# A change to a kernel

A Trainium2 kernel in Tile for eight cores. Each change is traced through the code before it is run; then its result is given, and at the end why.

## The inputs

From the reference program:

~~~python
D_MODEL = 2048
BATCH = 1
SEQ = 256
DEPTH = 1
CHUNK = 64
M_WIDTH = D_MODEL // 2
R_WIDTH = D_MODEL - M_WIDTH
M_HEADS = 4
M_HEAD_DIM = M_WIDTH // M_HEADS
R_BLOCKS = 8
R_BLOCK_DIM = R_WIDTH // R_BLOCKS
CONV_WIDTH = 4
LRU_C = 8.0
N_GROUPS = 4
EXPERTS_PER_GROUP = 8
N_EXPERTS = N_GROUPS * EXPERTS_PER_GROUP
TOP_K = 2
D_EXPERT = D_MODEL // 4
MOE_BLOCK = 128
EPS = 1e-6
IN_SPLITS = [M_WIDTH, M_WIDTH, M_WIDTH, M_WIDTH, M_HEADS, M_HEADS, R_WIDTH, R_WIDTH]
IN_WIDTH = sum(IN_SPLITS)
kernel_name = 'hybrid_mlstm_rglru_hmoe_block'
_first_inputs = setup_float32
_narrow_inputs = setup_float32
~~~

The reference program's inputs, by name, type and shape, before any split over the cores:

~~~text
x: bfloat16 [1, 256, 2048]
c: bfloat16 [1, 2048]
w_ada: bfloat16 [1, 2048, 12288]
b_ada: bfloat16 [1, 12288]
w_in: bfloat16 [1, 2048, 6152]
b_gates: bfloat16 [1, 8]
conv_qk: bfloat16 [1, 4, 2048]
mh_norm_g: bfloat16 [1, 1024]
lru_conv_w: bfloat16 [1, 4, 1024]
lru_conv_b: bfloat16 [1, 1024]
w_lru_a: bfloat16 [1, 8, 128, 128]
b_lru_a: bfloat16 [1, 1024]
w_lru_x: bfloat16 [1, 8, 128, 128]
b_lru_x: bfloat16 [1, 1024]
lru_lambda: bfloat16 [1, 1024]
lru_norm_g: bfloat16 [1, 1024]
w_out: bfloat16 [1, 2048, 2048]
w_group: bfloat16 [1, 2048, 4]
b_group: bfloat16 [1, 4]
w_router: bfloat16 [1, 2048, 32]
b_router: bfloat16 [1, 32]
w_e_gate: bfloat16 [1, 32, 2048, 512]
w_e_up: bfloat16 [1, 32, 2048, 512]
w_e_down: bfloat16 [1, 32, 512, 2048]
final_g: bfloat16 [2048]
~~~

## The kernel

This version passes the check below. Parts that the changes do not touch are left out, as marked.

~~~python
import numpy as np
from contextlib import ExitStack
from concourse import bass, mybir
BF = mybir.dt.bfloat16
F32 = mybir.dt.float32
I32 = mybir.dt.int32
OP = mybir.AluOpType
AF = mybir.ActivationFunctionType
AX = mybir.AxisListType
A4 = ("core_a", "core_b")
A8 = ("core_a", "core_b", "hbm")
ALL = [list(range(8))]
EPS = 1e-6
LN64 = 4.1588830833596715
def input_shard_spec():
    return {
        "mh_norm_g": (None, A4),
        "lru_conv_w": (None, None, A4),
        "lru_conv_b": (None, A4),
        "b_lru_a": (None, A4),
        "b_lru_x": (None, A4),
        "lru_lambda": (None, A4),
# ... lines 23 to 30 left out
def kernel(tc, ins, outs):
    nc = tc.nc
    V, S, G, T, Y = nc.vector, nc.scalar, nc.gpsimd, nc.tensor, nc.sync
    tab = np.zeros((8, 16), np.float32)
    for r in range(8):
        tab[r, r] = 1.0
        tab[r, 8 + r // 2] = 1.0
    sel_tab = nc.inline_tensor(tab)
    pid = nc.partition_id()
    h4 = pid // 2
    par = pid % 2
    with tc.sbuf_pool(name="cst", bufs=1) as cst, tc.sbuf_pool(name="wring", bufs=11) as wring, \
            tc.sbuf_pool(name="big", bufs=3) as big, tc.sbuf_pool(name="sm", bufs=2) as sm, \
            tc.psum_pool(name="pa", bufs=4) as pa, tc.psum_pool(name="pb", bufs=4) as pb:
        def bank(pool=pb):
            return pool.tile([128, 512], F32, name="bank")
        def wtile():
            return wring.tile([128, 4096], BF, name="w")
        def bigt(dt=BF):
            return big.tile([128, 4096], BF, name="bigt")
        ag1 = cst.tile([128, 8, 4], F32, name="ag1")
        agh = cst.tile([128, 8, 38], F32, name="agh")
        yall = cst.tile([128, 8, 2, 256], BF, name="yall")
        x1all = cst.tile([128, 8, 2, 256], BF, name="x1all")
        lgall = cst.tile([128, 8, 2, 37], F32, name="lgall")
        rs = yall
        fin = x1all
        fss = cst.tile([128, 8, 2], F32, name="fss")
        stream = []
        def dep(inst, other, sync=False):
            tc.add_manual_dep(inst.ins, other.ins.name, mybir.DependencyInfo(mybir.DependencyClass.Sync if sync else mybir.DependencyClass.NoSync, mybir.DependencyReason.DATA), reason="order")
        def bulk1(out, in_, **kw):
            d = Y.dma_start(out=out, in_=in_, **kw)
            if len(stream) >= 4:
                dep(d, stream[-4], True)
            stream.append(d)
        def bulk(out, in_, split, **kw):
            for q in range(4):
                if split == 1 and out.shape[1] == 2:
                    o, i = out[:, q // 2, (q % 2) * 1024:(q % 2 + 1) * 1024], in_[:, q // 2, (q % 2) * 1024:(q % 2 + 1) * 1024]
                else:
                    w = out.shape[1] // 4
                    o, i = out[:, q * w:(q + 1) * w], in_[:, q * w:(q + 1) * w]
                bulk1(o, i, **kw)
        def table(name, after):
            p = S.preload_act_table_set(name)
            if after is not None:
                dep(p, after)
            return p
        cT = cst.tile([128, 16], BF, name="cT")
        Y.dma_start(out=cT[:], in_=ins["c"][0].rearrange("(p a) -> p a", a=16))
        prow = cst.tile([14, 256], BF, name="prow")
        cq = ins["conv_qk"][0].rearrange("j (g c) -> j g c", g=2)
        Y.dma_start(out=prow[0:4, :], in_=cq[:, 0, bass.ds(h4 * 256, 256)])
        x_sb = big.tile([128, 2, 2048], BF, name="bigt")
        xv = ins["x"][0].rearrange("(t p) c -> p t c", p=128)
        Y.dma_start(out=x_sb[:, 0], in_=xv[:, 0])
        Y.dma_start(out=x_sb[:, 1], in_=xv[:, 1])
        idf = cst.tile([128, 128], F32, name="idf")
        G.memset(idf[:], 0.0)
        G.affine_select(out=idf[:], in_=idf[:], compare_op=OP.not_equal, fill=1.0, base=0, pattern=[[-1, 128]], channel_multiplier=1)
        brow = cst.tile([6, 256], BF, name="brow")
        G.dma_start(out=brow[:], in_=ins["b_ada"][0].rearrange("(s r c) -> s r c", s=6, r=8)[:, bass.ds(pid, 1), :].rearrange("s r c -> s (r c)"))
        G.dma_start(out=prow[4:8, :], in_=cq[:, 1, bass.ds(h4 * 256, 256)])
        for i, n in enumerate(["mh_norm_g", "lru_conv_b", "b_lru_a", "b_lru_x", "lru_lambda", "lru_norm_g"]):
            G.dma_start(out=prow[8 + i:9 + i, :], in_=ins[n][:])
        G.dma_start(out=prow[0:4, :], in_=ins["lru_conv_w"][0], cond=par > 0)
        wav = ins["w_ada"][0].rearrange("(p a) (s r c) -> p a s r c", p=128, s=6, r=8)
        wada = {}
        def load_ada(s):
            t = wtile()
            v = t[:].rearrange("p (a c) -> p a c", c=256)
            bulk(v, wav[:, :, s, bass.ds(pid, 1), :].rearrange("p a r c -> p a (r c)"), 8)
            wada[s] = v
        load_ada(1)
        load_ada(0)
        wr = cst.tile([128, 2, 36], BF, name="wr")
        bg = cst.tile([1, 8], BF, name="bg")
        brt = cst.tile([1, 36], BF, name="brt")
        fgb = cst.tile([128, 256], BF, name="fgb")
        wlr = cst.tile([128, 2, 2, 128], BF, name="wlr")
        oh = cst.tile([128, 16], F32, name="oh")
        xsh = cst.tile([128, 2, 256], BF, name="xsh")
        wiv = ins["w_in"][0].rearrange("(a p) c -> p a c", p=128)
        c0 = par * 4104
        def load_in(c, cond=None):
            t = wtile()
            v = t[:].rearrange("p (a c) -> p a c", c=256)
            kw = {} if cond is None else dict(cond=cond)
            bulk(v, wiv[:, :, bass.ds(c, 256)], 8, **kw)
            return v
# ... lines 122 to 124 left out
        wg = cst.tile([128, 16, 8], BF, name="wg")
        Y.dma_start(out=wg[:], in_=wiv[:, :, 4096:4104])
        G.dma_start(out=oh[:], in_=sel_tab[bass.ds(pid, 1), :].rearrange("o c -> (o c)").partition_broadcast(128))
        G.dma_start(out=bg[:], in_=ins["b_gates"][:])
        Y.dma_start(out=wlr[:, 0], in_=ins["w_lru_a"][0].rearrange("n c d -> c n d"), cond=par > 0)
        Y.dma_start(out=wlr[:, 1], in_=ins["w_lru_x"][0].rearrange("n c d -> c n d"), cond=par > 0)
        wC = load_in(h4 * 256 + 2048, evn)
        wD = load_in(h4 * 256 + 3072, evn)
        Y.dma_start(out=xsh[:], in_=xv[:, :, bass.ds(pid * 256, 256)])
        G.dma_start(out=wr[:, :, 0:4], in_=ins["w_group"][0].rearrange("(i p) c -> p i c", p=128))
        G.dma_start(out=wr[:, :, 4:36], in_=ins["w_router"][0].rearrange("(i p) c -> p i c", p=128))
        G.dma_start(out=brt[:, 0:4], in_=ins["b_group"][:])
        G.dma_start(out=brt[:, 4:36], in_=ins["b_router"][:])
# ... lines 138 to 144 left out
        Y.dma_start(out=fgb[:], in_=ins["final_g"][:].partition_broadcast(128))
        wex = []
        ev = [ins[n][0].rearrange("(g r) a b -> g r a b", r=8) for n in ("w_e_gate", "w_e_up", "w_e_down")]
        for j in range(4):
            tl = []
            for k in range(3):
                src = ev[k][j, bass.ds(pid, 1)].rearrange("r a b -> (r a) b").rearrange("(a p) f -> p a f", p=128)
                n = 8 if k < 2 else 2
                for q in range(2):
                    t = wtile()
                    v = t[:].rearrange("p (a f) -> p a f", a=n)
                    bulk(v, src[:, q * n:(q + 1) * n, :], n // 2)
                    tl.append(v)
            wex.append(tl)
        idb = cst.tile([128, 128], BF, name="idb")
        V.tensor_copy(idb[:], idf[:])
        onef = cst.tile([128, 128], F32, name="onef")
        V.memset(onef[:], 1.0)
        oneb = cst.tile([128, 256], BF, name="oneb")
        V.memset(oneb[:], 1.0)
        e6 = cst.tile([6, 6, 2], BF, name="e6")
        V.memset(e6[:], 0.0)
        V.tensor_copy(e6[:, :, 0], idf[0:6, 0:6])
        upf = cst.tile([128, 128], F32, name="upf")
        G.affine_select(out=upf[:], in_=onef[:], compare_op=OP.is_ge, fill=0.0, base=0, pattern=[[1, 128]], channel_multiplier=-1)
        sub = cst.tile([128, 128], BF, name="sub")
        G.affine_select(out=sub[:], in_=oneb[:, 0:128], compare_op=OP.is_gt, fill=0.0, base=0, pattern=[[1, 128]], channel_multiplier=-1)
        neg = cst.tile([128, 128], F32, name="neg")
        V.tensor_scalar(neg[:], upf[:], -1e30, 1e30, OP.mult, OP.add)
        iot = cst.tile([128, 256], BF, name="iot")
        G.iota(iot[:], pattern=[[1, 256]], base=1, channel_multiplier=0, allow_small_or_imprecise_dtypes=True)
        epst = cst.tile([128, 3], F32, name="epst")
# ... lines 177 to 180 left out
        def rsq(out, ssum, scale, tb=None):
            i = S.activation(out, ssum, AF.Ln, bias=eps, scale=scale)
            if tb is not None:
                dep(i, tb)
            return S.activation(out, out, AF.Exp, scale=-0.5)
        with tc.collective(replica_groups=ALL, sems=11, shared_outs=[ag1[:], agh[:], yall[:], x1all[:], lgall[:], fss[:]]) as cc:
            ct = sm.tile([128, 16], F32, name="ct")
# ... lines 188 to 191 left out
            cs = sm.tile([128, 16], F32, name="cs")
            V.tensor_tensor(cs[:], ct[:], cT[:], OP.mult)
            chl = cst.tile([128, 16, 2], BF, name="chl")
            V.tensor_copy(chl[:, :, 0], cs[:])
            V.tensor_tensor(chl[:, :, 1], cs[:], chl[:, :, 0], OP.subtract)
            mod = cst.tile([128, 6, 2], F32, name="mod")
# ... lines 198 to 210 left out
            ss = cst.tile([128, 3], F32, name="ss")
            rst = cst.tile([128, 2], F32, name="rst")
            sq = big.tile([128, 2, 2048], BF, name="bigt")
# ... lines 214 to 242 left out
            my1 = cst.tile([128, 4], F32, name="my1")
# ... lines 244 to 248 left out
            pc = cst.tile([128, 2, 14], F32, name="pc")
# ... lines 250 to 260 left out
            dg = mx.tile([128, 2, 2, 4, 128], BF, name="dg")
# ... lines 262 to 265 left out
            rawA = mx.tile([128, 2, 259], BF, name="rawA")
            rawB = mx.tile([128, 2, 259], BF, name="rawB")
# ... lines 268 to 278 left out
            ls = cst.tile([128, 2], F32, name="ls")
            lab = sm.tile([128, 2], F32, name="lab")
# ... lines 281 to 299 left out
            def conv(k, raw, p, after=None):
                for i in range(2):
                    for j in range(4):
                        m = T.matmul(p[:, i * 256:(i + 1) * 256], dg[:, k, i, j, :], raw[:, i, j:j + 256], start=(j == 0), stop=(j == 3))
                        if after is not None:
                            dep(m, after)
                            after = None
                return m
# ... lines 308 to 315 left out
            ysend = cst.tile([128, 2, 256], BF, name="ysend")
            gm = mx.tile([128, 2, 2, 4], F32, name="gm")
            V.tensor_tensor(gm[:].rearrange("p t k c -> p (t k) c"), gp[:, 0:16].rearrange("p (t c) -> p t c", c=4),
                            oh[:, 8:12].unsqueeze(1).broadcast_to([128, 4, 4]), OP.mult)
            gif = mx.tile([128, 2, 2], F32, name="gif")
            V.tensor_reduce(gif[:].rearrange("p t k -> p (t k)"), gm[:].rearrange("p t k c -> p (t k) c"), AX.X, OP.add)
            ig, fg = gif[:, :, 0], gif[:, :, 1]
            lf = mx.tile([128, 2], F32, name="lf")
            ab = mx.tile([128, 2], F32, name="ab")
# ... lines 325 to 330 left out
            lfb = mx.tile([128, 2, 128], F32, name="lfb")
# ... lines 332 to 334 left out
            def cums(after):
                dep(T.matmul(fp[:, 0:1], upf[:], lf[:, 0:1], start=True, stop=True), after)
                T.matmul(fp[:, 1:2], onef[:], lf[:, 0:1], start=True, stop=False)
                T.matmul(fp[:, 1:2], upf[:], lf[:, 1:2], start=False, stop=True)
                T.matmul(fp[:, 256:384], lfb[:, 0], upf[:], start=True, stop=True)
                T.matmul(fp[:, 384:512], lfb[:, 0], onef[:], start=True, stop=False)
                return T.matmul(fp[:, 384:512], lfb[:, 1], upf[:], start=False, stop=True)
            m = inproj(wB, rawB, m, cums)
            xr = mx.tile([128, 2, 256], F32, name="xr")
            xrb = mx.tile([128, 2, 256], BF, name="xrb")
# ... lines 345 to 347 left out
            ac = mx.tile([128, 2], F32, name="ac")
            V.tensor_tensor(ac[:], ig, fp[:, 0:2], OP.subtract)
            acb = mx.tile([128, 2], F32, name="acb")
            V.tensor_scalar(acb[:], ac[:], -LN64, None, OP.add)
            dgA = mx.tile([128, 2, 128], F32, name="dgA")
            for t in range(2):
                V.tensor_scalar(dgA[:, t], idf[:], ac[:, t:t + 1], None, OP.mult)
            wrf = cst.tile([128, 2, 36], F32, name="wrf")
            G.tensor_copy(wrf[:], wr[:])
            b8 = cst.tile([1, 36], F32, name="b8")
            G.tensor_scalar(b8[:], brt[:], 0.125, None, OP.mult)
            with tc.If(evn) as cnd:
# ... lines 360 to 362 left out
                zer = mx.tile([128, 256], F32, name="zer")
                V.memset(zer[:], 0.0)
                M = mx.tile([128, 256], F32, name="M")
                V.tensor_tensor_scan(M[:], ap[:, 0:256], zer[:], 0.0, OP.max, OP.max)
                X = mx.tile([128, 3, 128], F32, name="X")
# ... lines 368 to 370 left out
                E = mx.tile([128, 3, 128], F32, name="E")
                dep(S.activation(E[:, 0:2], X[:, 0:2], AF.Exp, bias=acb[:, 0:1], scale=-1.0), tb)
                S.activation(E[:, 2], X[:, 2], AF.Exp, bias=acb[:, 1:2], scale=-1.0)
                emb = mx.tile([128, 256], F32, name="emb")
# ... lines 375 to 379 left out
                for k, p in enumerate((cvA, cvB)):
                    th = mx.tile([128, 512], F32, name=f"th{k}")
                    lastk = S.activation(th[:], p[:], AF.Tanh, scale=0.5)
                    dep(lastk, tb)
                    qt = mx.tile([128, 2, 256], BF, name=f"qk{k}")
# ... lines 385 to 387 left out
                va = mx.tile([128, 2, 256], BF, name="va")
# ... lines 389 to 402 left out
                P = mx.tile([128, 3, 128], BF, name="P")
                V.tensor_tensor(P[:].rearrange("p a c -> p (a c)"), sp[:, 0:384], E[:].rearrange("p a c -> p (a c)"), OP.mult)
                og = mx.tile([128, 2, 256], F32, name="og")
                gh = mx.tile([128, 2], F32, name="gh")
                V.tensor_scalar(gh[:], pc[:, :, 8], 0.5, None, OP.mult)
                def oproj(i, lo, hi, p, after):
                    for a in range(lo, hi):
                        m = T.matmul(p[:, 0:256], wD[:, a, i * 128:(i + 1) * 128], hnT[:, a], start=(a == 0), stop=(a == 15))
                        if after is not None:
                            dep(m, after)
                            after = None
                    return m
# ... lines 415 to 420 left out
                den = mx.tile([128, 256], F32, name="den")
                d2 = mx.tile([128, 256], BF, name="d2")
# ... lines 423 to 428 left out
                nsq = mx.tile([128, 2, 256], BF, name="nsq")
# ... lines 430 to 443 left out
                ng = mx.tile([128, 2, 256], F32, name="nog")
# ... lines 445 to 457 left out
            with cnd.Else():
                hb = mx.tile([128, 2, 2], F32, name="hb")
# ... lines 460 to 462 left out
                for k in range(2):
                    p = bank()
                    tt = mx.tile([128, 2, 256], F32, name=f"tg{k}")
# ... lines 466 to 472 left out
                aa = mx.tile([128, 2, 256], F32, name="og")
# ... lines 474 to 476 left out
                ge = mx.tile([128, 2, 256], F32, name="th0")
                gq = mx.tile([128, 2, 256], F32, name="th1")
                V.scalar_tensor_tensor(gq[:], gr, 0.044715, gr, OP.mult, OP.mult)
                V.scalar_tensor_tensor(gq[:], gq[:], 1.0, gr, OP.add, OP.mult)
                tl_ = mx.tile([128, 2, 256], F32, name="tl")
# ... lines 482 to 498 left out
                ysq = mx.tile([128, 2, 256], BF, name="nsq")
                sp = bank()
                rr = mx.tile([128, 2, 256], F32, name="nog")
# ... lines 502 to 512 left out
            lt = lts.enter_context(tc.sbuf_pool(name="lt", bufs=2, reuse_waits="tile"))
            inc = cc.remote_dma_broadcast_einops(yall[:], ysend[:], remote_sem=cc.sems[1], repeat="R p i c -> S p R i c")
            lastT = adaln([3])
            payh = cst.tile([128, 38], F32, name="payh")
            shb = lt.tile([128, 2, 128], F32, name="shb2", bufs=1)
# ... lines 518 to 527 left out
            sc2 = cst.tile([128, 2], F32, name="sc2")
            V.tensor_scalar(sc2[:], mod[:, 4, :], 1.0, None, OP.add)
            wsc = cst.tile([128, 2, 36], F32, name="wsc")
# ... lines 531 to 533 left out
            xshT = cst.tile([128, 2, 256], F32, name="xshT")
# ... lines 535 to 547 left out
            x1T = cst.tile([128, 2, 256], F32, name="x1T")
            x1b = cst.tile([128, 2, 256], BF, name="x1b")
            sqT = lt.tile([128, 2, 256], F32, name="sqT", bufs=1)
            xsT = lt.tile([128, 2, 256], BF, name="xsT", bufs=1)
            pay = cst.tile([128, 2, 37], F32, name="pay")
# ... lines 553 to 589 left out
            def nxt():
                rot[0] += 1
                return P8[5 + rot[0] % 3]
            cc.wait_inc(cc.sems[2], inch, acquire=[agh[:]])
            lb = lt.tile([128, 36], F32, name="lb", bufs=1)
            V.tensor_reduce(lb[:], agh[:, :, 2:38].rearrange("p r c -> p c r"), AX.X, OP.add)
            cc.wait_inc(cc.sems[4], incl, acquire=[lgall[:]])
            lg = lt.tile([128, 2, 37], F32, name="lg", bufs=1)
            V.tensor_reduce(lg[:].rearrange("p t c -> p (t c)"), lgall[:].rearrange("p r t c -> p (t c) r"), AX.X, OP.add)
            r2 = cst.tile([128, 2], F32, name="r2")
            rsq(r2[:], lg[:, :, 36], 1.0 / 2048, tbr)
            L = lt.tile([128, 2, 36], F32, name="L", bufs=1)
            for t in range(2):
                V.scalar_tensor_tensor(L[:, t], lg[:, t, 0:36], r2[:, t:t + 1], lb[:], OP.mult, OP.add)
            gx = lt.tile([128, 2], F32, name="gx", bufs=1)
            V.tensor_reduce(gx[:], L[:, :, 0:4], AX.X, OP.max)
            ge = lt.tile([128, 2, 4], F32, name="gexp", bufs=1)
            V.tensor_tensor(ge[:], L[:, :, 0:4], gx[:].unsqueeze(2).broadcast_to([128, 2, 4]), OP.subtract)
            pen = lt.tile([128, 2, 4], F32, name="pen", bufs=1)
            V.tensor_scalar(pen[:], ge[:], 0.0, -1e30, OP.is_lt, OP.mult)
            S.activation(ge[:], ge[:], AF.Exp)
            Lm = lt.tile([128, 2, 4, 8], F32, name="Lm", bufs=1)
            for t in range(2):
                V.tensor_tensor(Lm[:, t], L[:, t, 4:36].rearrange("p (g e) -> p g e", g=4), pen[:, t].unsqueeze(2).broadcast_to([128, 4, 8]), OP.add)
            m8 = lt.tile([128, 2, 8], F32, name="m8", bufs=1)
            for t in range(2):
                V.max(m8[:, t], Lm[:, t].rearrange("p g e -> p (g e)"))
            sel = lt.tile([128, 2, 32], F32, name="sel", bufs=1)
            ms = lt.tile([128, 2, 4], F32, name="ms", bufs=1)
            msb = lt.tile([128, 2, 4], BF, name="msb", bufs=1)
            tmp = lt.tile([128, 8, 8], F32, name="tmp", bufs=1)
            tmp2 = lt.tile([128, 8, 8], F32, name="tmp2", bufs=1)
            ohv = oh[:, 0:8].unsqueeze(1).broadcast_to([128, 4, 8])
            for t in range(2):
                lv = Lm[:, t].rearrange("p g e -> p (g e)")
                V.tensor_scalar(sel[:, t], lv, m8[:, t, 1:2], None, OP.is_ge)
                V.tensor_tensor(tmp2[:, 4 * t:4 * t + 4], sel[:, t].rearrange("p (g e) -> p g e", g=4), ohv, OP.mult)
            V.tensor_reduce(ms[:].rearrange("p t g -> p (t g)"), tmp2[:], AX.X, OP.add)
            V.tensor_copy(msb[:], ms[:])
            pp = nxt()
            T.matmul(pp[:, 0:4], sub[:], msb[:, 0], start=True, stop=True)
            T.matmul(pp[:, 4:8], oneb[:, 0:128], msb[:, 0], start=True, stop=False)
            T.matmul(pp[:, 4:8], sub[:], msb[:, 1], start=False, stop=True)
            T.matmul(pp[:, 8:12], oneb[:, 0:128], msb[:, 0], start=True, stop=False)
            T.matmul(pp[:, 8:12], oneb[:, 0:128], msb[:, 1], start=False, stop=True)
            ci = cst.tile([1, 4], I32, name="ci")
            V.tensor_scalar(ci[:], pp[0:1, 8:12], 64.0, None, OP.max)
            ps_ = lt.tile([128, 2, 4], F32, name="ps_", bufs=1)
            V.scalar_tensor_tensor(ps_[:].rearrange("p t g -> p (t g)"), pp[:, 0:8], 1.0, ms[:].rearrange("p t g -> p (t g)"), OP.add, OP.mult)
            Sel = lt.tile([128, 4, 2, 256], BF, name="Sel", bufs=1)
            Wsl = lt.tile([128, 4, 2, 256], BF, name="Wsl", bufs=1)
            def select(j, after=None):
                for t in range(2):
                    i = V.tensor_scalar(Sel[:, j, t], iot[:], ps_[:, t, j:j + 1], r2[:, t:t + 1], OP.is_equal, OP.mult)
                    if after is not None:
                        dep(i, after)
            select(0)
            nm = lt.tile([128, 2], F32, name="nm", bufs=1)
            V.tensor_scalar(nm[:], m8[:, :, 0], -1.0, None, OP.mult)
            Pe = lt.tile([128, 2, 32], F32, name="Pe", bufs=1)
            es = lt.tile([128, 2], F32, name="es", bufs=1)
            gs = lt.tile([128, 2], F32, name="gs", bufs=1)
# ... lines 652 to 658 left out
            ws = lt.tile([128, 2, 4], F32, name="ws", bufs=1)
            for t in range(2):
                V.tensor_tensor(tmp[:, 4 * t:4 * t + 4], Pe[:, t].rearrange("p (g e) -> p g e", g=4), ohv, OP.mult)
            V.tensor_reduce(ws[:].rearrange("p t g -> p (t g)"), tmp[:], AX.X, OP.add)
            V.tensor_tensor(ws[:], ws[:], es[:].unsqueeze(2).broadcast_to([128, 2, 4]), OP.mult)
            cc.wait_inc(cc.sems[3], inc, acquire=[x1all[:]])
            acc = lt.tile([128, 2, 2048], BF, name="acc", bufs=1)
            y0s = lt.tile([128, 4, 2048], BF, name="y0s", bufs=1)
            pcs = lt.tile([128, 4, 2, 128], BF, name="pcs", bufs=1)
            regs, calls = [], []
            def dmm(j, o, l, rr_, **kw):
                if j < 0:
                    T.matmul(o, l, rr_, **kw)
                    return
                rg, mv = regs[j]
                m = T.matmul(o.shape_from_register(rg), l, rr_.shape_from_register(rg), **kw)
                tc.add_manual_dep(m.ins, mv.ins.name, mybir.DependencyInfo(mybir.DependencyClass.NoSync, mybir.DependencyReason.DATA), reason="shape")
            def gather(j):
                xg_t = bigt()
                xg = xg_t[:].rearrange("p (a c) -> p a c", c=256)
                for g in range(8):
                    p = P8[g % 3]
                    for k in range(2):
                        for t in range(2):
                            dmm(j or -1, p[:, k * 256:(k + 1) * 256], x1all[:, g, t, k * 128:(k + 1) * 128], Sel[:, j, t, :], start=(t == 0), stop=(t == 1))
                    if g in (2, 5) and j == 0:
                        ci2 = lt.tile([1, 4], I32, name="ci2")
                        dep(V.tensor_copy(ci2[:], ci[:]), last)
                        for q in range(2):
                            q += 2 * (g == 5)
                            cv = T.value_load(ci2[0:1, q:q + 1], min_val=64, max_val=256)
                            rg = T.shape_register(3 + q)
                            mv = T.move_shape([rg], [[(1, cv)]])
                            regs.append((rg, mv))
                    if g % 2 == 0:
                        last = V.tensor_tensor(xg[:, 2 * g:2 * g + 2], p[:].rearrange("p (k c) -> p k c", k=2), agh[:, g, 0:2].unsqueeze(2).broadcast_to([128, 2, 256]), OP.add)
                    else:
                        for k in range(2):
                            S.activation(xg[:, 2 * g + k], p[:, k * 256:(k + 1) * 256], AF.Identity, bias=agh[:, g, k:k + 1])
                return xg, last
            def slotT(j, st, out):
                pt = nxt()
                for t in range(2):
                    T.transpose(pt[:].bitcast(BF)[:, t * 128:(t + 1) * 128], Wsl[:, j, t, st * 128:(st + 1) * 128], idb[:])
                V.tensor_copy(out.rearrange("p t c -> p (t c)"), pt[:].bitcast(BF)[:, 0:256])
            def combine(js, t, ps, acc_first, stop):
                for c in range(4):
                    p = ps[c]
                    if acc_first:
                        T.matmul(p[:], idb[:], acc[:, t, c * 512:(c + 1) * 512], start=True, stop=False)
                    for q in js:
                        T.matmul(p[:], pcs[:, q, t, :], y0s[:, q, c * 512:(c + 1) * 512], start=(not acc_first and q == js[0]), stop=(stop and q == js[-1]))
            def evict(o, p, c):
                if c % 2:
                    V.tensor_copy(o, p[:])
                else:
                    S.copy(o, p[:])
            def down(j, hh, st, y):
                if j == 3 and st == 0:
                    ps4 = P8[5:8] + P8[0:1]
                    for ht in range(4):
                        for c in range(4):
                            T.matmul(ps4[c][:], hh[:, ht, st * 128:(st + 1) * 128], wex[j][4 + ht // 2][:, ht % 2, c * 512:(c + 1) * 512], start=(ht == 0), stop=(ht == 3))
                    for c in range(4):
                        evict(y[:, c * 512:(c + 1) * 512], ps4[c], c)
                else:
                    for c in range(4):
                        p = nxt()
                        for ht in range(4):
                            T.matmul(p[:], hh[:, ht, st * 128:(st + 1) * 128], wex[j][4 + ht // 2][:, ht % 2, c * 512:(c + 1) * 512], start=(ht == 0), stop=(ht == 3))
                        evict(y[:, c * 512:(c + 1) * 512], p, c)
            G.memset(acc[:], 0.0)
            xg, last0 = gather(0)
            for j in range(1, 4):
                select(j, last0)
            for j in range(4):
                for t in range(2):
                    dep(V.tensor_scalar(Wsl[:, j, t], iot[:], ps_[:, t, j:j + 1], ws[:, t, j:j + 1], OP.is_equal, OP.mult), last0)
            calls = [nc.values_load(ci[0:1, j:j + 1], min_val=64, max_val=256) for j in range(4)]
            for j in range(4):
                slotT(j, 0, pcs[:, j])
                hh = lt.tile([128, 4, 256], BF, name="hh")
                for ht in range(4):
                    p = P8[3 + ht % 2]
                    for k in range(2):
                        for a in range(16):
                            dmm(j, p[:, k * 256:(k + 1) * 256], wex[j][2 * k + a // 8][:, a % 8, ht * 128:(ht + 1) * 128], xg[:, a, :], start=(a == 0), stop=(a == 15))
                    si = lt.tile([128, 256], F32, name="si")
                    lsilu = S.activation(si[:], p[:, 0:256], AF.Silu)
                    dep(lsilu, tbs)
                    V.tensor_tensor(hh[:, ht], si[:], p[:, 256:512], OP.mult)
                if j < 3:
                    xg, _ = gather(j + 1)
                with tc.If(calls[j] > 128):
                    y1 = lt.tile([128, 2048], BF, name="y1", bufs=1)
                    down(j, hh, 1, y1)
                    p1 = lt.tile([128, 2, 128], BF, name="p1", bufs=1)
                    slotT(j, 1, p1[:])
                    for t in range(2):
                        for c in range(4):
                            p = nxt()
                            T.matmul(p[:], p1[:, t, :], y1[:, c * 512:(c + 1) * 512], start=True, stop=True)
                            V.tensor_tensor(acc[:, t, c * 512:(c + 1) * 512], acc[:, t, c * 512:(c + 1) * 512], p[:], OP.add)
                if j == 3:
                    combine([0, 1, 2], 0, P8[1:5], True, False)
                down(j, hh, 0, y0s[:, j])
                if j == 2:
                    for c in range(4):
                        p = nxt()
                        for q in range(3):
                            T.matmul(p[:], pcs[:, q, 1, :], y0s[:, q, c * 512:(c + 1) * 512], start=(q == 0), stop=(q == 2))
                        V.tensor_tensor(acc[:, 1, c * 512:(c + 1) * 512], acc[:, 1, c * 512:(c + 1) * 512], p[:], OP.add)
            snd_t = bigt()
            incr = []
            for t in range(2):
                ps4 = P8[1:5] if t == 0 else P8[5:8] + P8[0:1]
                for c in range(4):
                    p = ps4[c]
                    if t == 1:
                        T.matmul(p[:], idb[:], acc[:, t, c * 512:(c + 1) * 512], start=True, stop=False)
                    T.matmul(p[:], pcs[:, 3, t, :], y0s[:, 3, c * 512:(c + 1) * 512], start=False, stop=True)
                    evict(snd_t[:, t * 2048 + c * 512:t * 2048 + (c + 1) * 512], p, c)
                incr.append(cc.remote_dma_broadcast_einops(rs[:, :, t, :], snd_t[:, t * 2048:(t + 1) * 2048], remote_sem=cc.sems[5 + t], rearrange="R p (S c) -> S p R c"))
            tbf = table("natural_log_exp_and_others", lsilu)
            x1 = lt.tile([128, 2, 256], F32, name="x1", bufs=1)
            g2b = lt.tile([128, 256], F32, name="g2b", bufs=1)
# ... lines 785 to 790 left out
            for i in range(2):
                dgt = lt.tile([128, 128], F32, name="shb")
# ... lines 793 to 795 left out
            zb = cst.tile([128, 2, 256], BF, name="zb")
            zs = cst.tile([128, 2], F32, name="zs")
            ob = big.tile([128, 2, 2048], BF, name="bigt")
            ov = outs[0][0].rearrange("(t p) c -> p t c", p=128)
            incs = []
            for t in range(2):
# ... lines 802 to 805 left out
                z = lt.tile([128, 256], F32, name="z")
                V.tensor_tensor(z[:], p[:, 0:256], g2b[:], OP.mult)
                V.tensor_tensor(z[:], z[:], x1[:, t], OP.add)
                dmp = lt.tile([128, 256], F32, name="dmp")
# ... lines 810 to 814 left out
            for t in range(2):
                inc, inc2 = incs[t]
                cc.wait_inc(cc.sems[9 + t], inc2, acquire=[fss[:, :, t:t + 1]])
                fs = lt.tile([128, 1], F32, name="fs")
                V.tensor_reduce(fs[:], fss[:, :, t], AX.X, OP.add)
                fr = lt.tile([128, 1], F32, name="fr")
# ... lines 821 to 828 left out
~~~

## The check

Each version is built for the chip and then run in the instruction-level simulator with its race detector on. The run must end, and the outputs must be finite and agree with the reference within bounds. A version can fail by a data race, a semaphore race, a deadlock, NaN or inf, wrong values, a read of memory that it has not written, or a refusal by the build. The simulator fills memory that was never written with NaN and refuses most reads of bytes that still belong to an earlier tile. Tile gives a tile its slot at its first write; tiles of one tag take their slots in the order in which the code first writes them, while other ready work may be reordered; a deadlock over slots is found when the kernel is built. The race detector takes semaphore waits and drains, with what follows from them, as order. Queue order serves between TensorE's matmuls and transposes, except in the row-tile case below; on another engine it does not order a compute instruction's write after an earlier compute instruction's read, whatever the distance. It also counts as data races, when nothing orders them, two engines on one PSUM bank and 32-partition quadrant, reads included; two matmuls from different row tiles of one tiling mode into one bank and quadrant; and two Pool instructions in which different Q7 cores both read or both write the same 16 partitions, the cores being counted from each operand's start partition. A wait on an engine's compute instruction covers its earlier compute instructions. Most reads of SBUF or PSUM bytes last written under another tensor's name are refused, padding included.

## Change 1, to the kernel above

~~~diff
--- before.py
+++ after.py
@@ -31,10 +31,12 @@
 def kernel(tc, ins, outs):
     nc = tc.nc
     V, S, G, T, Y = nc.vector, nc.scalar, nc.gpsimd, nc.tensor, nc.sync
-    tab = np.zeros((8, 16), np.float32)
+    tab = np.zeros((8, 66), np.float32)
     for r in range(8):
         tab[r, r] = 1.0
-        tab[r, 8 + r // 2] = 1.0
+        tab[r, 32 + r // 2] = 1.0
+        tab[r, 36:42] = [4 * u + r // 2 + 1 for u in range(6)]
+        tab[r, 42:66] = range(8, 32)
     sel_tab = nc.inline_tensor(tab)
     pid = nc.partition_id()
     h4 = pid // 2
@@ -109,7 +111,7 @@
         brt = cst.tile([1, 36], BF, name="brt")
         fgb = cst.tile([128, 256], BF, name="fgb")
         wlr = cst.tile([128, 2, 2, 128], BF, name="wlr")
-        oh = cst.tile([128, 16], F32, name="oh")
+        oh = cst.tile([128, 66], F32, name="oh")
         xsh = cst.tile([128, 2, 256], BF, name="xsh")
         wiv = ins["w_in"][0].rearrange("(a p) c -> p a c", p=128)
         c0 = par * 4104
@@ -143,19 +145,15 @@
         bulk(wo, ins["w_out"][0].rearrange("(a p) c -> p a c", p=128), 8)
         load_ada(5)
         Y.dma_start(out=fgb[:], in_=ins["final_g"][:].partition_broadcast(128))
-        wex = []
-        ev = [ins[n][0].rearrange("(g r) a b -> g r a b", r=8) for n in ("w_e_gate", "w_e_up", "w_e_down")]
-        for j in range(4):
-            tl = []
-            for k in range(3):
-                src = ev[k][j, bass.ds(pid, 1)].rearrange("r a b -> (r a) b").rearrange("(a p) f -> p a f", p=128)
-                n = 8 if k < 2 else 2
-                for q in range(2):
-                    t = wtile()
-                    v = t[:].rearrange("p (a f) -> p a f", a=n)
-                    bulk(v, src[:, q * n:(q + 1) * n, :], n // 2)
-                    tl.append(v)
-            wex.append(tl)
+        wex0 = []
+        for k, n_ in enumerate(("w_e_gate", "w_e_up", "w_e_down")):
+            src = ins[n_][0, 0:8][bass.ds(pid, 1)].rearrange("r a b -> (r a) b").rearrange("(a p) f -> p a f", p=128)
+            n = 8 if k < 2 else 2
+            for q in range(2):
+                t = wtile()
+                v = t[:].rearrange("p (a f) -> p a f", a=n)
+                bulk(v, src[:, q * n:(q + 1) * n, :], n // 2)
+                wex0.append(v)
         idb = cst.tile([128, 128], BF, name="idb")
         V.tensor_copy(idb[:], idf[:])
         onef = cst.tile([128, 128], F32, name="onef")
@@ -316,7 +314,7 @@
             ysend = cst.tile([128, 2, 256], BF, name="ysend")
             gm = mx.tile([128, 2, 2, 4], F32, name="gm")
             V.tensor_tensor(gm[:].rearrange("p t k c -> p (t k) c"), gp[:, 0:16].rearrange("p (t c) -> p t c", c=4),
-                            oh[:, 8:12].unsqueeze(1).broadcast_to([128, 4, 4]), OP.mult)
+                            oh[:, 32:36].unsqueeze(1).broadcast_to([128, 4, 4]), OP.mult)
             gif = mx.tile([128, 2, 2], F32, name="gif")
             V.tensor_reduce(gif[:].rearrange("p t k -> p (t k)"), gm[:].rearrange("p t k c -> p (t k) c"), AX.X, OP.add)
             ig, fg = gif[:, :, 0], gif[:, :, 1]
@@ -614,36 +612,74 @@
             m8 = lt.tile([128, 2, 8], F32, name="m8", bufs=1)
             for t in range(2):
                 V.max(m8[:, t], Lm[:, t].rearrange("p g e -> p (g e)"))
+            NU = 6
             sel = lt.tile([128, 2, 32], F32, name="sel", bufs=1)
-            ms = lt.tile([128, 2, 4], F32, name="ms", bufs=1)
-            msb = lt.tile([128, 2, 4], BF, name="msb", bufs=1)
-            tmp = lt.tile([128, 8, 8], F32, name="tmp", bufs=1)
-            tmp2 = lt.tile([128, 8, 8], F32, name="tmp2", bufs=1)
-            ohv = oh[:, 0:8].unsqueeze(1).broadcast_to([128, 4, 8])
-            for t in range(2):
-                lv = Lm[:, t].rearrange("p g e -> p (g e)")
-                V.tensor_scalar(sel[:, t], lv, m8[:, t, 1:2], None, OP.is_ge)
-                V.tensor_tensor(tmp2[:, 4 * t:4 * t + 4], sel[:, t].rearrange("p (g e) -> p g e", g=4), ohv, OP.mult)
-            V.tensor_reduce(ms[:].rearrange("p t g -> p (t g)"), tmp2[:], AX.X, OP.add)
-            V.tensor_copy(msb[:], ms[:])
+            selb = lt.tile([128, 2, 32], BF, name="selb", bufs=1)
+            for t in range(2):
+                V.tensor_scalar(sel[:, t], Lm[:, t].rearrange("p g e -> p (g e)"), m8[:, t, 1:2], None, OP.is_ge)
+            V.tensor_copy(selb[:], sel[:])
             pp = nxt()
-            T.matmul(pp[:, 0:4], sub[:], msb[:, 0], start=True, stop=True)
-            T.matmul(pp[:, 4:8], oneb[:, 0:128], msb[:, 0], start=True, stop=False)
-            T.matmul(pp[:, 4:8], sub[:], msb[:, 1], start=False, stop=True)
-            T.matmul(pp[:, 8:12], oneb[:, 0:128], msb[:, 0], start=True, stop=False)
-            T.matmul(pp[:, 8:12], oneb[:, 0:128], msb[:, 1], start=False, stop=True)
-            ci = cst.tile([1, 4], I32, name="ci")
-            V.tensor_scalar(ci[:], pp[0:1, 8:12], 64.0, None, OP.max)
-            ps_ = lt.tile([128, 2, 4], F32, name="ps_", bufs=1)
-            V.scalar_tensor_tensor(ps_[:].rearrange("p t g -> p (t g)"), pp[:, 0:8], 1.0, ms[:].rearrange("p t g -> p (t g)"), OP.add, OP.mult)
-            Sel = lt.tile([128, 4, 2, 256], BF, name="Sel", bufs=1)
-            Wsl = lt.tile([128, 4, 2, 256], BF, name="Wsl", bufs=1)
+            T.matmul(pp[:, 0:32], sub[:], selb[:, 0], start=True, stop=True)
+            T.matmul(pp[:, 32:64], oneb[:, 0:128], selb[:, 0], start=True, stop=False)
+            T.matmul(pp[:, 32:64], sub[:], selb[:, 1], start=False, stop=True)
+            T.matmul(pp[:, 64:96], oneb[:, 0:128], selb[:, 0], start=True, stop=False)
+            T.matmul(pp[:, 64:96], oneb[:, 0:128], selb[:, 1], start=False, stop=True)
+            psel = lt.tile([128, 2, 32], F32, name="psel", bufs=1)
+            V.scalar_tensor_tensor(psel[:].rearrange("p t e -> p (t e)"), pp[:, 0:64], 1.0, sel[:].rearrange("p t e -> p (t e)"), OP.add, OP.mult)
+            ps_ = lt.tile([128, 2, NU + 1], F32, name="ps_", bufs=1)
+            ws = lt.tile([128, 2, NU + 1], F32, name="ws", bufs=1)
+            t8 = lt.tile([128, 2, 8], F32, name="t8", bufs=1)
+            oh8 = oh[:, 0:8].unsqueeze(1).broadcast_to([128, 2, 8])
+            V.tensor_tensor(t8[:], psel[:, :, 0:8], oh8, OP.mult)
+            V.tensor_reduce(ps_[:, :, 0:1], t8[:], AX.X, OP.add)
+            Sel = lt.tile([128, NU + 1, 2, 256], BF, name="Sel", bufs=1)
+            Wsl = lt.tile([128, NU + 1, 2, 256], BF, name="Wsl", bufs=1)
             def select(j, after=None):
                 for t in range(2):
                     i = V.tensor_scalar(Sel[:, j, t], iot[:], ps_[:, t, j:j + 1], r2[:, t:t + 1], OP.is_equal, OP.mult)
                     if after is not None:
                         dep(i, after)
-            select(0)
+                return i
+            lsel = select(0)
+            act = lt.tile([128, 24], F32, name="act", bufs=1)
+            dep(V.tensor_scalar(act[:], pp[:, 72:96], 0.0, None, OP.is_gt), lsel)
+            cnt = lt.tile([128, 32], F32, name="cnt", bufs=1)
+            V.tensor_copy(cnt[:], pp[:, 64:96])
+            cum = lt.tile([128, 24], F32, name="cum", bufs=1)
+            V.tensor_tensor_scan(cum[:], onef[:, 0:24], act[:], 0.0, OP.mult, OP.add)
+            V.tensor_tensor(act[:], act[:], cum[:], OP.mult)
+            U = lt.tile([128, NU, 24], F32, name="U", bufs=1)
+            V.tensor_tensor(U[:], act[:].unsqueeze(1).broadcast_to([128, NU, 24]), oh[:, 36:36 + NU].unsqueeze(2).broadcast_to([128, NU, 24]), OP.is_equal)
+            ti = lt.tile([1, NU, 24], F32, name="ti", bufs=1)
+            fi = lt.tile([1, 16], F32, name="fi", bufs=1)
+            ci = cst.tile([1, 16], I32, name="ci")
+            V.tensor_tensor(ti[:], U[0:1], oh[0:1, 42:66].unsqueeze(1).broadcast_to([1, NU, 24]), OP.mult)
+            V.tensor_reduce(fi[:, 8:8 + NU], ti[:], AX.X, OP.add)
+            V.tensor_copy(ci[:, 8:8 + NU], fi[:, 8:8 + NU])
+            tj = lt.tile([1, NU, 24], F32, name="tj", bufs=1)
+            V.tensor_tensor(tj[:], U[0:1], cnt[0:1, 8:32].unsqueeze(1).broadcast_to([1, NU, 24]), OP.mult)
+            V.tensor_reduce(fi[:, 1:1 + NU], tj[:], AX.X, OP.add)
+            tk = lt.tile([1, 8], F32, name="tk", bufs=1)
+            V.tensor_tensor(tk[:], cnt[0:1, 0:8], oh[0:1, 0:8], OP.mult)
+            V.tensor_reduce(fi[:, 0:1], tk[:], AX.X, OP.add)
+            ci2 = cst.tile([1, 8], I32, name="ci2")
+            V.tensor_scalar(ci2[:, 0:1 + NU], fi[:, 0:1 + NU], 64.0, None, OP.max)
+            V.tensor_copy(ci2[:, 7:8], cum[0:1, 23:24])
+            wexu = []
+            for u in range(NU):
+                eid = Y.value_load(ci[0:1, 8 + u:9 + u], min_val=0, max_val=31)
+                tl = []
+                for k, n_ in enumerate(("w_e_gate", "w_e_up", "w_e_down")):
+                    src = ins[n_][0][bass.ds(eid, 1)].rearrange("r a b -> (r a) b")
+                    t = wtile()
+                    if k < 2:
+                        v = t[:].rearrange("p (a f) -> p a f", f=256)
+                        bulk(v, src.rearrange("(a p) f -> p a f", p=128)[:, :, bass.ds(par * 256, 256)], 8, cond=eid > 0)
+                    else:
+                        v = t[:].rearrange("p (a f) -> p a f", f=2048)
+                        bulk(v, src.rearrange("(h a p) f -> p h a f", p=128, a=2)[:, bass.ds(par, 1)].rearrange("p h a f -> p (h a) f"), 1, cond=eid > 0)
+                    tl.append(v)
+                wexu.append(tl)
             nm = lt.tile([128, 2], F32, name="nm", bufs=1)
             V.tensor_scalar(nm[:], m8[:, :, 0], -1.0, None, OP.mult)
             Pe = lt.tile([128, 2, 32], F32, name="Pe", bufs=1)
@@ -656,23 +692,24 @@
             tbs = table("silu_and_others", lastexp)
             V.tensor_tensor(es[:], es[:], gs[:], OP.mult)
             V.reciprocal(es[:], es[:])
-            ws = lt.tile([128, 2, 4], F32, name="ws", bufs=1)
-            for t in range(2):
-                V.tensor_tensor(tmp[:, 4 * t:4 * t + 4], Pe[:, t].rearrange("p (g e) -> p g e", g=4), ohv, OP.mult)
-            V.tensor_reduce(ws[:].rearrange("p t g -> p (t g)"), tmp[:], AX.X, OP.add)
-            V.tensor_tensor(ws[:], ws[:], es[:].unsqueeze(2).broadcast_to([128, 2, 4]), OP.mult)
+            for t in range(2):
+                V.tensor_scalar(Pe[:, t], Pe[:, t], es[:, t:t + 1], None, OP.mult)
             cc.wait_inc(cc.sems[3], inc, acquire=[x1all[:]])
             acc = lt.tile([128, 2, 2048], BF, name="acc", bufs=1)
-            y0s = lt.tile([128, 4, 2048], BF, name="y0s", bufs=1)
-            pcs = lt.tile([128, 4, 2, 128], BF, name="pcs", bufs=1)
-            regs, calls = [], []
+            ylast = lt.tile([128, 2048], BF, name="ylast", bufs=1)
+            pcl = lt.tile([128, 2, 128], BF, name="pcl", bufs=1)
+            regs = {}
+            def shape_of(j):
+                cv = T.value_load(ci2[0:1, j:j + 1], min_val=64, max_val=256)
+                rg = T.shape_register(3 + j % 2)
+                regs[j] = (rg, T.move_shape([rg], [[(1, cv)]]))
             def dmm(j, o, l, rr_, **kw):
                 if j < 0:
-                    T.matmul(o, l, rr_, **kw)
-                    return
+                    return T.matmul(o, l, rr_, **kw)
                 rg, mv = regs[j]
                 m = T.matmul(o.shape_from_register(rg), l, rr_.shape_from_register(rg), **kw)
                 tc.add_manual_dep(m.ins, mv.ins.name, mybir.DependencyInfo(mybir.DependencyClass.NoSync, mybir.DependencyReason.DATA), reason="shape")
+                return m
             def gather(j):
                 xg_t = bigt()
                 xg = xg_t[:].rearrange("p (a c) -> p a c", c=256)
@@ -681,15 +718,8 @@
                     for k in range(2):
                         for t in range(2):
                             dmm(j or -1, p[:, k * 256:(k + 1) * 256], x1all[:, g, t, k * 128:(k + 1) * 128], Sel[:, j, t, :], start=(t == 0), stop=(t == 1))
-                    if g in (2, 5) and j == 0:
-                        ci2 = lt.tile([1, 4], I32, name="ci2")
-                        dep(V.tensor_copy(ci2[:], ci[:]), last)
-                        for q in range(2):
-                            q += 2 * (g == 5)
-                            cv = T.value_load(ci2[0:1, q:q + 1], min_val=64, max_val=256)
-                            rg = T.shape_register(3 + q)
-                            mv = T.move_shape([rg], [[(1, cv)]])
-                            regs.append((rg, mv))
+                    if g == 3 and j == 0:
+                        shape_of(0)
                     if g % 2 == 0:
                         last = V.tensor_tensor(xg[:, 2 * g:2 * g + 2], p[:].rearrange("p (k c) -> p k c", k=2), agh[:, g, 0:2].unsqueeze(2).broadcast_to([128, 2, 256]), OP.add)
                     else:
@@ -701,85 +731,83 @@
                 for t in range(2):
                     T.transpose(pt[:].bitcast(BF)[:, t * 128:(t + 1) * 128], Wsl[:, j, t, st * 128:(st + 1) * 128], idb[:])
                 V.tensor_copy(out.rearrange("p t c -> p (t c)"), pt[:].bitcast(BF)[:, 0:256])
-            def combine(js, t, ps, acc_first, stop):
-                for c in range(4):
-                    p = ps[c]
-                    if acc_first:
-                        T.matmul(p[:], idb[:], acc[:, t, c * 512:(c + 1) * 512], start=True, stop=False)
-                    for q in js:
-                        T.matmul(p[:], pcs[:, q, t, :], y0s[:, q, c * 512:(c + 1) * 512], start=(not acc_first and q == js[0]), stop=(stop and q == js[-1]))
             def evict(o, p, c):
                 if c % 2:
                     V.tensor_copy(o, p[:])
                 else:
                     S.copy(o, p[:])
-            def down(j, hh, st, y):
-                if j == 3 and st == 0:
-                    ps4 = P8[5:8] + P8[0:1]
-                    for ht in range(4):
-                        for c in range(4):
-                            T.matmul(ps4[c][:], hh[:, ht, st * 128:(st + 1) * 128], wex[j][4 + ht // 2][:, ht % 2, c * 512:(c + 1) * 512], start=(ht == 0), stop=(ht == 3))
-                    for c in range(4):
-                        evict(y[:, c * 512:(c + 1) * 512], ps4[c], c)
-                else:
+            def addacc(pc_, y):
+                for t in range(2):
                     for c in range(4):
                         p = nxt()
-                        for ht in range(4):
-                            T.matmul(p[:], hh[:, ht, st * 128:(st + 1) * 128], wex[j][4 + ht // 2][:, ht % 2, c * 512:(c + 1) * 512], start=(ht == 0), stop=(ht == 3))
-                        evict(y[:, c * 512:(c + 1) * 512], p, c)
-            G.memset(acc[:], 0.0)
-            xg, last0 = gather(0)
-            for j in range(1, 4):
-                select(j, last0)
-            for j in range(4):
-                for t in range(2):
-                    dep(V.tensor_scalar(Wsl[:, j, t], iot[:], ps_[:, t, j:j + 1], ws[:, t, j:j + 1], OP.is_equal, OP.mult), last0)
-            calls = [nc.values_load(ci[0:1, j:j + 1], min_val=64, max_val=256) for j in range(4)]
-            for j in range(4):
-                slotT(j, 0, pcs[:, j])
+                        T.matmul(p[:], pc_[:, t, :], y[:, c * 512:(c + 1) * 512], start=True, stop=True)
+                        V.tensor_tensor(acc[:, t, c * 512:(c + 1) * 512], acc[:, t, c * 512:(c + 1) * 512], p[:], OP.add)
+            def down(hh, nh, wd, st, y):
+                ps4 = P8[5:8] + P8[0:1]
+                for ht in range(nh):
+                    for c in range(4):
+                        T.matmul(ps4[c][:], hh[:, ht, st * 128:(st + 1) * 128], wd(ht)[:, c * 512:(c + 1) * 512], start=(ht == 0), stop=(ht == nh - 1))
+                for c in range(4):
+                    evict(y[:, c * 512:(c + 1) * 512], ps4[c], c)
+            def expert(j, wg_, nh, wd, call, prev):
+                xg, last = gather(j)
+                if prev:
+                    addacc(pcl, ylast)
                 hh = lt.tile([128, 4, 256], BF, name="hh")
-                for ht in range(4):
+                for ht in range(nh):
                     p = P8[3 + ht % 2]
                     for k in range(2):
                         for a in range(16):
-                            dmm(j, p[:, k * 256:(k + 1) * 256], wex[j][2 * k + a // 8][:, a % 8, ht * 128:(ht + 1) * 128], xg[:, a, :], start=(a == 0), stop=(a == 15))
+                            dmm(j, p[:, k * 256:(k + 1) * 256], wg_(k, a)[:, ht * 128:(ht + 1) * 128], xg[:, a, :], start=(a == 0), stop=(a == 15))
                     si = lt.tile([128, 256], F32, name="si")
-                    lsilu = S.activation(si[:], p[:, 0:256], AF.Silu)
-                    dep(lsilu, tbs)
+                    dep(S.activation(si[:], p[:, 0:256], AF.Silu), tbs)
                     V.tensor_tensor(hh[:, ht], si[:], p[:, 256:512], OP.mult)
-                if j < 3:
-                    xg, _ = gather(j + 1)
-                with tc.If(calls[j] > 128):
+                with tc.If(call > 128):
                     y1 = lt.tile([128, 2048], BF, name="y1", bufs=1)
-                    down(j, hh, 1, y1)
+                    down(hh, nh, wd, 1, y1)
                     p1 = lt.tile([128, 2, 128], BF, name="p1", bufs=1)
                     slotT(j, 1, p1[:])
-                    for t in range(2):
-                        for c in range(4):
-                            p = nxt()
-                            T.matmul(p[:], p1[:, t, :], y1[:, c * 512:(c + 1) * 512], start=True, stop=True)
-                            V.tensor_tensor(acc[:, t, c * 512:(c + 1) * 512], acc[:, t, c * 512:(c + 1) * 512], p[:], OP.add)
-                if j == 3:
-                    combine([0, 1, 2], 0, P8[1:5], True, False)
-                down(j, hh, 0, y0s[:, j])
-                if j == 2:
-                    for c in range(4):
-                        p = nxt()
-                        for q in range(3):
-                            T.matmul(p[:], pcs[:, q, 1, :], y0s[:, q, c * 512:(c + 1) * 512], start=(q == 0), stop=(q == 2))
-                        V.tensor_tensor(acc[:, 1, c * 512:(c + 1) * 512], acc[:, 1, c * 512:(c + 1) * 512], p[:], OP.add)
+                    addacc(p1, y1)
+                slotT(j, 0, pcl[:])
+                down(hh, nh, wd, 0, ylast)
+                return last
+            G.memset(acc[:], 0.0)
+            tm = lt.tile([128, NU, 24], F32, name="tm", bufs=2)
+            for t in range(2):
+                V.tensor_tensor(tm[:], U[:], psel[:, t, 8:32].unsqueeze(1).broadcast_to([128, NU, 24]), OP.mult)
+                V.tensor_reduce(ps_[:, t, 1:1 + NU], tm[:], AX.X, OP.add)
+            for t in range(2):
+                tw = lt.tile([128, NU, 24], F32, name="tm", bufs=2)
+                V.tensor_tensor(tw[:], U[:], Pe[:, t, 8:32].unsqueeze(1).broadcast_to([128, NU, 24]), OP.mult)
+                V.tensor_reduce(ws[:, t, 1:1 + NU], tw[:], AX.X, OP.add)
+            V.tensor_tensor(t8[:], Pe[:, :, 0:8], oh8, OP.mult)
+            V.tensor_reduce(ws[:, :, 0:1], t8[:], AX.X, OP.add)
+            def wsel(j):
+                for t in range(2):
+                    V.tensor_scalar(Wsl[:, j, t], iot[:], ps_[:, t, j:j + 1], ws[:, t, j:j + 1], OP.is_equal, OP.mult)
+            wsel(0)
+            for j in range(1, NU + 1):
+                select(j)
+                wsel(j)
+            calls = [nc.values_load(ci2[0:1, j:j + 1], min_val=64, max_val=256) for j in range(NU + 1)]
+            nact = nc.values_load(ci2[0:1, 7:8], min_val=0, max_val=24)
+            expert(0, lambda k, a: wex0[2 * k + a // 8][:, a % 8], 4, lambda ht: wex0[4 + ht // 2][:, ht % 2], calls[0], False)
+            for u in range(NU):
+                wu = wexu[u]
+                with tc.If(nact > 4 * u):
+                    shape_of(u + 1)
+                    expert(u + 1, lambda k, a: wu[k][:, a], 2, lambda ht: wu[2][:, ht], calls[u + 1], True)
             snd_t = bigt()
             incr = []
             for t in range(2):
                 ps4 = P8[1:5] if t == 0 else P8[5:8] + P8[0:1]
                 for c in range(4):
                     p = ps4[c]
-                    if t == 1:
-                        T.matmul(p[:], idb[:], acc[:, t, c * 512:(c + 1) * 512], start=True, stop=False)
-                    T.matmul(p[:], pcs[:, 3, t, :], y0s[:, 3, c * 512:(c + 1) * 512], start=False, stop=True)
+                    T.matmul(p[:], idb[:], acc[:, t, c * 512:(c + 1) * 512], start=True, stop=False)
+                    T.matmul(p[:], pcl[:, t, :], ylast[:, c * 512:(c + 1) * 512], start=False, stop=True)
                     evict(snd_t[:, t * 2048 + c * 512:t * 2048 + (c + 1) * 512], p, c)
                 incr.append(cc.remote_dma_broadcast_einops(rs[:, :, t, :], snd_t[:, t * 2048:(t + 1) * 2048], remote_sem=cc.sems[5 + t], rearrange="R p (S c) -> S p R c"))
-            tbf = table("natural_log_exp_and_others", lsilu)
+            tbf = table("natural_log_exp_and_others", None)
             x1 = lt.tile([128, 2, 256], F32, name="x1", bufs=1)
             g2b = lt.tile([128, 256], F32, name="g2b", bufs=1)
             p = nxt()
~~~

### Trace

1. Hunks in order.
   - `tab`/`oh` grow from 16 to 66 columns. The head one-hot moves to 32:36, unit targets sit at 36:42, and expert ids 8..31 at 42:66.
   - `wex` (24 ring tiles) becomes `wex0` (6 tiles, expert `pid`).
   - The `gm` operand becomes `oh[:, 32:36]`.
   - Routing now covers all 32 experts: `selb`, `psel`, `act`, `cum`, `U`, `fi`, `ci`, `ci2`. It is followed by 18 ring tiles `wexu`, loaded under `cond=eid > 0`.
   - `ws` now comes from scaled `Pe`. `y0s`/`pcs` become `ylast`/`pcl`, and shape registers alternate between 3 and 4.
   - `gather`, `down`, `addacc` and `expert` are reworked. Units run under `tc.If(nact > 4 * u)`.
   - The final combine uses `acc`, `pcl`, `ylast`; `tbf` loses its ordering edge.

2. Table indices. For core r=5, `tab[5, 36:42]` is 4u+2+1 = 3, 7, ..., 23. For r=7 it is 4, 8, ..., 24. Columns 32..35 hold the head one-hot, so `oh[:, 32:36]` matches the former 8:12. Columns 42:66 hold 24 values, which equals `range(8, 32)`. Consistent.

3. Positions. `pp[:, 0:32]` holds exclusive counts for t=0, 32:64 those for t=1, and 64:96 totals. Each group closes before the next `start=True`, so a cleared bit cannot hurt an open sum, as the Trainium skill's PSUM page on `has_written` requires. `psel` = (pp+1)*sel, so an unselected token has 0. `iot` starts at `base=1` and 0 never matches. Good.

4. Unit assignment. `act` becomes 0/1 and `cum` is its running count: state*1 + act. Then `act*cum` gives rank 1..nact for active experts and 0 for inactive ones. `U[u]` is 1 where the rank equals 4u + r//2 + 1. `fi[8:14]` gets the expert id, or 0 when no rank matches. `fi[1:7]` gets counts and `fi[0]` the own expert's count. Every column that `ci`/`ci2` conversions read is written first: 8:14, 0:7, and `ci2[7]` from `cum[23]`.

5. Halving. Cores 2k and 2k+1 share r//2 and take `par*256` of the gate/up columns. For down, `(h a p)` with a=2 gives h=2, so `par` picks rows par*256..+255, matching the hidden half. The partial outputs are summed across cores by the existing exchange. `[128,16,256]` and `[128,2,2048]` each fill 4096 elements. `bulk` splits the first into 4 blocks of w=4 and the second by half rows. Sound.

6. Do the ring slots deadlock? There are 11 slots, with 6 for `wex0` and 3 per unit. Unit tiles beyond the free slots wait for expert 0 or earlier units, and nothing in those experts waits for a later unit's weights. A slot is handed out at first write, in code order u=0..5. The consumer order is the same, so no cycle follows from the printed lines.

7. Accumulation. Expert 0 writes `pcl`, `ylast`. Unit 0 first does `addacc(pcl, ylast)`, then overwrites both. If units stop at u, the last pair remains pending and the final combine adds it with `acc`. `nact > 4u` is monotone, so no gap arises. `acc` is zeroed by `G.memset` beforehand. The tracked tiles give the read-then-overwrite ordering.

8. Shape registers. Unit 1 (j=2) reuses register 3 from j=0. Could j=0 matmuls still be pending? Unit 0 reads `ylast` of expert 0 and unit 1 reads unit 0's, so j=0's matmuls precede. `shape_of(0)` runs at g=3, before any `dmm(0)`.

9. PSUM beyond the runtime count. `gather(0)` uses `dmm(-1)` and fills P8[0..2] fully. For j≥1 the columns past the count keep finite old data, now including `down` output in P8[0]. Those slots meet zero `Wsl`, so they drop out while finite. P8[3], P8[4] for j=0 see the same count as the passing version. `down` writes whole banks.

10. `hh` for units: only `ht` 0 and 1 are written, and `down(..., nh=2)` reads only those. `wu[k][:, a]` has 16 a-values of 256 columns; `ht*128` reaches 256. In bounds.

11. Conditional loads: who writes `wexu[u]` before it is read? The only writer is `bulk(v, ..., cond=eid > 0)`. The reader is `expert(u + 1, ...)`, whose guard is `nact > 4 * u`, not `eid > 0`. Take nact=24: unit 5 has targets 21..24, all present, so every guarded read has a load. Take nact=22: at u=5, 22 > 20 holds on all cores. Cores 0..3 have targets 21 and 22 and load. Cores 4..7 have targets 23 and 24, so `fi` is 0, eid=0, and all twelve DMAs are skipped. Those cores still enter `expert(6, ...)`.

12. What do they read there? `wu[k][:, a]` goes into TensorE as stationary data. With 11 slots and 24 late tiles, the slot was held earlier by other "w" tiles. Its bytes were last written under an earlier tile, since the skipped DMA wrote nothing. Zero `Wsl` would keep the numbers harmless if finite, but the check refuses a read of bytes belonging to an earlier tile. In the passing kernel, `wC`/`wD` are loaded with `evn` and the shown `wD` read sits in `tc.If(evn)`: guard and condition agree. Here they do not.

13. Does nact hit such a value? Failure needs nact not divisible by 4. A unit count rounded up over 4 pairs leaves some pair idle in the last entered unit whenever nact mod 4 is 1, 2 or 3. Routing is one group per token, then 2 of its 8 experts, over 256 tokens, with a bias `lb` common to all tokens. Some of the 24 experts may well get no token. Loads at nact=24 equal the old volume (one whole expert plus six halves), so the design pays only when some are inactive. The inputs do not settle the number.

14. Remaining places.
   - `tbf` without `after` may load its table early, but a load is placed before every activation that needs one, so values hold.
   - Space: `Sel`/`Wsl` grow by 3072 bytes each, while `y0s` to `ylast` frees 12288 and `pcs` to `pcl` 1536. The pool shrinks even with the small tiles.
   - `V.tensor_reduce(ps_[:, :, 0:1], ...)` keeps a trailing 1; element counts agree.
   - `eid` is loaded on Y and used only by Y's DMAs. Register pressure from 6 ids plus 8 loaded values is not stated by the Trainium skill.
   - Lines 652 to 658, which fill `Pe`, are left out.

15. Weighing. The arithmetic holds, and no race or cycle appears. One fault follows from the lines: step 12's read of unloaded ring slots on idle pairs. It depends on the active count, being certain when nact mod 4 is nonzero and absent at 24 or another multiple of 4. The forecast is a refused stale read in the last entered unit, with a pass as the alternative should every entered unit be full.

Verdict before the run: it reads memory that it has not written, or goes out of bounds (chance of passing: 36 in 100).

### Result

The version read memory that it had not written, or went out of bounds.

~~~text
concourse.bass_interp.WorkerFailure: Worker process crashed during simulation: 7 (exit code 1), 8 (exit code 1)
Worker 7 raised RuntimeError: Attempt to read data for sbuf tensor w_1287 (id: 155) accessed memory that's potentially conflicting with
- w_1196 (line 50, id: 144)
(The other workers' errors are in this exception's `raised`, and on stderr.)
~~~

## Trying a fix

Steps 11 and 12 found this: `w_1287` is likely a `wexu` tile whose loads `eid > 0` skipped, and `w_1196` its slot's earlier holder. Workers 7 and 8 alone failing fits an idle last pair, r//2 = 3. The guard must equal `eid > 0` on each core.

~~~diff
--- before.py
+++ after.py
@@ -665,5 +665,5 @@
             ci2 = cst.tile([1, 8], I32, name="ci2")
             V.tensor_scalar(ci2[:, 0:1 + NU], fi[:, 0:1 + NU], 64.0, None, OP.max)
-            V.tensor_copy(ci2[:, 7:8], cum[0:1, 23:24])
+            V.scalar_tensor_tensor(ci2[:, 7:8], cum[0:1, 23:24], 4.0, oh[0:1, 36:37], OP.add, OP.subtract)
             wexu = []
             for u in range(NU):
@@ -791,9 +791,9 @@
                 wsel(j)
             calls = [nc.values_load(ci2[0:1, j:j + 1], min_val=64, max_val=256) for j in range(NU + 1)]
-            nact = nc.values_load(ci2[0:1, 7:8], min_val=0, max_val=24)
+            nact = nc.values_load(ci2[0:1, 7:8], min_val=0, max_val=27)
             expert(0, lambda k, a: wex0[2 * k + a // 8][:, a % 8], 4, lambda ht: wex0[4 + ht // 2][:, ht % 2], calls[0], False)
             for u in range(NU):
                 wu = wexu[u]
-                with tc.If(nact > 4 * u):
+                with tc.If(nact > 4 * u + 3):
                     shape_of(u + 1)
                     expert(u + 1, lambda k, a: wu[k][:, a], 2, lambda ht: wu[2][:, ht], calls[u + 1], True)
~~~

The loaded value becomes nact + 3 - r//2, between 0 and 27, so the guard holds exactly when 4u + r//2 + 1 <= nact, which is when `eid` is nonzero. An idle pair keeps its pending `pcl` and `ylast` for the final combine. No tile or register is added. The remaining risk is a fault that the stop hid: a race around slots reused across the arms, or output error from the reworked accumulation. A pass is somewhat more likely. Chance of passing: 70 in 100.

The patched version passed the check.

The run bears out that the guard and the load condition now agree on every core. It tests the three changed lines together, and a chip was not tried. This cures the fault: an idle pair no longer enters the unit, so the stale read is not made. It adds no wait and gives up no part of the change. The code shows no second place to mend, since `wex0` loads without a condition.

## Why change 1 failed

The rule comes from the check's statement: most reads of bytes last written under another tensor's name are refused. A load under a runtime condition writes nothing on a core where the condition is false, so most reads of its tile need a guard that implies it on that core, unless something else has written the bytes under that tile's name. Nothing else writes the `wexu` tiles. Before the change the expert weights in `wex` were loaded on every core without a condition, and the only guard around their use, `calls[j] > 128` for the second half of the slots, had no load condition to match.

On a chip likely only the checker objects (not run). With no match `ps_` is 0, `iot` starts at 1, so `Sel` and `Wsl` are zero, and the count of 64 skips the second half. The stale slot holds finite weights, so its product with zero adds nothing.

The trace in hindsight. The verdict was right, and by the right cause. Steps 11 and 12 decided it, and both hold.

Step 13 left the active count open; the result settles that it is not a multiple of 4 in this run. Step 14's doubt on registers is settled for the build: the patched version keeps the same six ids and eight loaded values. Its remark on `Pe` rested on left-out lines, which played no part. Step 6's view that the ring cannot deadlock is supported, since the program was built and the patched version ran to its end.

To carry over. When loads become conditional and their use sits under a different runtime guard, check for every core that the guard implies the load's condition or that something else has written the tile, above all in the last, partly filled round.
